# A change to a kernel

A Trainium2 kernel in raw Bass. Each change is traced through the code before it is run; then its result is given, and at the end why.

## The inputs

From the reference program:

~~~python
D_MODEL = 2048
BATCH = 1
SEQ = 256
DEPTH = 2
N_A_LAYERS = DEPTH // 2
N_B_LAYERS = DEPTH - N_A_LAYERS
SSM_WIDTH = D_MODEL // 2
SSM_GROUP = 16
SSM_GROUPS = SSM_WIDTH // SSM_GROUP
SSM_STATE = 64
DT_MIN = 0.001
DT_MAX = 0.1
N_HEADS = 16
HEAD_DIM = 128
N_KV_HEADS = 4
HEADS_PER_KV = N_HEADS // N_KV_HEADS
ATTN_WIDTH = N_HEADS * HEAD_DIM
KV_WIDTH = N_KV_HEADS * HEAD_DIM
N_BRANCH = 3
CMP_BLOCK = 32
CMP_STRIDE = 16
SEL_BLOCK = 64
N_SELECT = 16
WINDOW = 512
Q_BLOCK = 64
B_IN_WIDTH = ATTN_WIDTH * (1 + N_BRANCH) + N_BRANCH * N_HEADS
LN_EPS = 1e-5
DEEPNORM_ALPHA = (2 * DEPTH) ** 0.25
DEEPNORM_BETA = (8 * DEPTH) ** -0.25
MASK_VALUE = -1e30
FORCE_SCORE = 1e6
N_RET_HEADS = D_MODEL // (2 * HEAD_DIM)
N_NA_HEADS = D_MODEL // (2 * HEAD_DIM)
N_DIFF_HEADS = D_MODEL // (2 * HEAD_DIM)
N_X_HEADS = 4
X_HEAD_DIM = 128
N_MEM = 256
GRID_W = 64
NA_WIN_ROWS = 8
NA_WIN_COLS = 16
RET_CHUNK = 128
ATTN_BLOCK = 128
FFN_HIDDEN = -((-8 * D_MODEL) // (3 * 256)) * 256
def setup_inputs(seed=0):
    out = dict(first_inputs(seed))
    for name, value in second_inputs(seed + 1).items():
        if name != "x":
            out[name + "_2"] = value
    return out
def setup_inputs(seed=0):
    import zlib
    import numpy as np
    out = dict(_drawn_inputs(seed))
    spreads = {}
    factors = {'a_lam_re': 64.0,
     'a_lam_im': 48.056,
     'a_log_dt': 50.376,
     'a_b_re': 64.0,
     'a_b_im': 64.0,
     'a_c_re': 64.0,
     'a_c_im': 64.0,
     'a_b_glu': 8.0,
     'cmp_pos_k': 8.0,
     'cmp_pos_v': 8.0,
     'norm_xattn_g_2': 8.0,
     'norm_mem_g_2': 8.0,
     'norm_ffn_g_2': 2.766,
     'ret_out_g_2': 5.851,
     'na_q_g_2': 8.0,
     'na_k_g_2': 8.0,
     'na_rpb_2': 3.428,
     'diff_q_g_2': 7.781,
     'diff_k_g_2': 5.177,
     'lambda_k2_2': 3.317,
     'diff_out_g_2': 5.717,
     'xq_g_2': 8.0,
     'xk_g_2': 8.0}
    for name, (base, spread) in spreads.items():
        noise = np.random.default_rng([zlib.crc32(name.encode()), seed]).standard_normal(out[name].shape)
        drawn = base * np.exp(spread * noise) if base else spread * noise
        out[name] = jnp.asarray(drawn.astype(out[name].dtype))
    for name, factor in factors.items():
        out[name] = (out[name] * factor).astype(out[name].dtype)
    return out
~~~

## The kernel

This version passes the check below. Parts that the changes do not touch are left out, as marked.

~~~python
import math
from itertools import chain as join
from contextlib import ExitStack
import numpy as np
import concourse.bass as bass
from concourse import mybir
F32 = mybir.dt.float32
F32R = mybir.dt.float32r
ALU = mybir.AluOpType
ACT = mybir.ActivationFunctionType
AX_X = mybir.AxisListType.X
P = 128
D = 2048
T = 256
# ... lines 15 to 21 left out
SSM_TILES = 8
# ... lines 23 to 29 left out
BRANCHES = 3
NGATE = BRANCHES * NH
H8 = 8
GRID = 64
ROWS = T // GRID
WIN_R, WIN_C = 8, 16
RPB_R, RPB_C = 2 * WIN_R - 1, 2 * WIN_C - 1
XH = 4
FFN = 5632
FFN_T = FFN // P
FFN_PARTS = (16, 16, 12)
DEPTH = 2
ALPHA = (2 * DEPTH) ** 0.25
LN_EPS, RMS_EPS = 1e-5, 1e-6
SCALE = DH ** -0.5
NEG = -1e30
LAM_INIT = 0.8 - 0.6 * math.exp(-0.3)
ROUND = 1.5 * 2.0 ** 23
TWO_PI = 2 * math.pi
PI2_A = 6.28125
PI2_B = float(np.float32(TWO_PI - PI2_A))
PI2_C = float(np.float32(TWO_PI - PI2_A - PI2_B))
TURN = float(np.nextafter(np.float32(TWO_PI), np.float32(0)))
def alternate(steps, blocks=None, counts=()):
    for k, _ in enumerate(steps):
        for _ in range(counts[k] if k < len(counts) else 0):
            next(blocks)
def wait_past(eng, sem, value):
    if not isinstance(value, int) or value > 0:
        eng.wait_ge(sem, value)
class Chain:
    def __init__(self, eng, sem):
        self.eng, self.sem, self.n = eng, sem, 0
    def add(self, ins):
        ins.then_inc(self.sem, 1)
        self.n += 1
    def settle(self):
        self.eng.wait_ge(self.sem, self.n)
class Dense:
    def __init__(self, plan, src, kt, cols, blocks, chunks, style, iters=1, hidden=False, joined=False):
        self.src, self.kt, self.cols, self.blocks, self.style = src, kt, cols, blocks, style
        self.iters, self.body, self.hidden = iters, chunks // iters, hidden
        self.block0, self.chunk0 = plan["blocks"], plan["chunks"]
        plan["blocks"] += chunks * blocks
        plan["chunks"] += chunks
        self.joined, self.joined0 = joined, plan["joined"]
        plan["joined"] += chunks if joined else 0
        self.end = plan["chunks"]
        assert kt * cols == SLOT
        assert iters == 1 or (self.body * blocks % SLOTS == 0 and self.body % 2 == 0)
    def pair(self, c):
        return (self.chunk0 + c) % 2
    def block(self, c, b):
        return self.block0 + c * self.blocks + b
    def blocks_before(self, i, c, b):
        return i * (self.body * self.blocks) + self.block(c, b)
    def lefts(self, i, c):
        return i * self.body + (self.joined0 + c + 1)
    def pair_uses(self, i, c):
        return i * (self.body // 2) + (self.chunk0 + c) // 2
class Loose:
    def __init__(self, plan, blocks):
        self.block0, self.blocks = plan["blocks"], blocks
        plan["blocks"] += blocks
def program(nc, a, out):
    ctx = ExitStack()
    with ctx:
        def sb(name, *shape, dt=F32):
            return ctx.enter_context(nc.sbuf_tensor(name, list(shape), dt))
        def ps(name, *shape):
            return ctx.enter_context(nc.psum_tensor(name, list(shape), F32))
        def sem(name):
            return ctx.enter_context(nc.semaphore(name))
        ring = sb("ring", P, SLOTS, SLOT)
        xtok = sb("xtok", P, MT, D)
        wH = sb("wH", P, SPLIT_SLOTS, SLOT, dt=F32R)
        wL = sb("wL", P, SPLIT_SLOTS, SLOT, dt=F32R)
        act2 = sb("act2", P, FT, 2, T, dt=F32R)
        actH, actL = act2[:, :, 0, :], act2[:, :, 1, :]
        with ExitStack() as over:
            hidH = over.enter_context(nc.sbuf_tensor("hidH", [P, FFN_PARTS[0], T], F32R))
            hidL = over.enter_context(nc.sbuf_tensor("hidL", [P, FFN_PARTS[0], T], F32R))
            ffn_tmp = over.enter_context(nc.sbuf_tensor("ffn_tmp", [P, 3, 2, T], F32))
            geluL = over.enter_context(nc.sbuf_tensor("geluL", [P, 8, T], F32R))
        geluH = hidL[:, 8:16, :]
        with ExitStack() as over:
            over.enter_context(nc.sbuf_tensor("below_gates", [P, 10752], F32))
            gateH = over.enter_context(nc.sbuf_tensor("gateH", [P, FT, NGATE], F32R))
            gateL = over.enter_context(nc.sbuf_tensor("gateL", [P, FT, NGATE], F32R))
        with ExitStack() as over:
            over.enter_context(nc.sbuf_tensor("below_lows", [P, 8192], F32))
            outL = over.enter_context(nc.sbuf_tensor("outL", [P, FT, T], F32R))
        xoH, xoL = hidH[:, 8:8 + XH, :], hidH[:, 12:12 + XH, :]
        arena = sb("arena", P, 14848)
        mem_kT = sb("mem_kT", P, DEPTH, XH, T)
        mem_v = sb("mem_v", P, DEPTH, MT, XH * DH)
        score = sb("score", P, 2, 512)
        probT = sb("probT", P, 2, 512)
        ident = sb("ident", P, P)
        flip = sb("flip", P, P)
        mean_of = sb("mean_of", P, P)
        causal = sb("causal", P, MT, T)
        earlier = sb("earlier", P, MT, T)
        later = causal
        time_row = earlier[:, 0, :]
        ssm = causal[:, :, :].rearrange("p m t -> p (m t)").rearrange("p (k j) -> p k j", j=32)
        cmp_mask = sb("cmp_mask", P, MT, NCMP)
        row_ok = sb("row_ok", P, MT)
        state_half = sb("state_half", P, 2)
        group_quarter = sb("group_quarter", P, 2, 4)
        group_half = sb("group_half", P, 2)
        col_mask = sb("col_mask", P, GRID)
        ldt2 = sb("ldt2", 96, 2)
        colsA = sb("colsA", P, P)
        colsB = sb("colsB", P, P)
        colsC = sb("colsC", P, P)
        consts = sb("consts", P, 5)
        decay = sb("decay", P, 4, 16)
        lam = sb("lam", P, 8)
        gates = sb("gates", P, MT, NGATE)
        w2 = sb("w2", P, 2, P)
        cmp_hid = sb("cmp_hid", P, 2, KVH * NCMP)
        cmp_bias = sb("cmp_bias", P, 2)
        kcmpT = sb("kcmpT", P, KVH, NCMP)
        spare = sb("spare", P, KVH * DH)
        vcmp = spare[0:NCMP, :].rearrange("p (g d) -> p g d", g=KVH)
        row_factor = spare[:, 0:T]
        rpb_pad = sb("rpb_pad", H8 * RPB_R, P)
        mark = sb("mark", P, 2)
        stats = sb("stats", P, MT, 24)
        moments = sb("moments", P, MT, 2)
        mean_sq = sb("mean_sq", P, MT)
        root = sb("root", P, MT)
        rstd = sb("rstd", P, MT)
        row_sums = sb("row_sums", P, MT, 4)
        head_rms = sb("head_rms", P, 2, 4)
        q_factor = sb("q_factor", P, MT * NH)
        neg_max = sb("neg_max", P, 2, MT)
        denom = sb("denom", P, 2, MT)
        factor = sb("factor", P, 2, MT)
        rpb_dram = nc.dram_tensor("rpb_scratch", [H8 * RPB_R, P], F32, kind="Internal").ap()
        acc = ps("acc", P, 4, 512)
        psA = ps("psA", P, 2, 512)
        psB = ps("psB", P, 512)
        psC = ps("psC", P, 512)
        turn_banks = [psA[:, 0, :], psA[:, 1, :], psB[:, :], psC[:, :]]
        def area(at, *shape):
            n = int(np.prod(shape))
            v = arena[:, at:at + n]
            if len(shape) == 2:
                return v.rearrange("p (a b) -> p a b", a=shape[0])
            if len(shape) == 3:
                return v.rearrange("p (a b c) -> p a b c", a=shape[0], b=shape[1])
            return v
        hs = area(10752, MT, D)
        rowsA, rowsB, rowsC = area(8192, P), area(8320, P), area(8448, P)
        uT, zT5, glT = (area(2048 * k, 8, T) for k in range(3))
        gT = uT
        s5_sin, s5_cos = ([area(4096 + 1024 * k + 512 * c, 2, T) for k in range(2)] for c in range(2))
        s5_work = [[area(6144 + 2048 * k + 512 * c, 2, T) for c in range(4)] for k in range(2)]
        b_raw, bbar_t = area(6144, 2, 512), area(7168, 512)
        turned_bc = [area(10240, 4, P), spare[:, :].rearrange("p (a b) -> p a b", a=4)]
        wide_bc = mem_v[:, 1].rearrange("p m d -> p (m d)")[:, 0:512].rearrange("p (a b) -> p a b", a=4)
        bbar = score
        c_raw = probT
        ln_rows = area(10752, 2, D)
        ln_out = area(4608, 4, 2, T)
        kcT = area(0, KVH + 1, T)
        vcT = area(1280, KVH + 1, T)
        ksT = area(2560, KVH, T)
        kwT = area(3584, KVH, T)
        v_slc = area(4608, MT, 512)
        v_win = area(5632, MT, 512)
        qT = area(6656, NH // 2, T)
        zT = area(8704, NH // 2, T)
# ... lines 205 to 261 left out
        h_ready, y_ready, y_summed, gelu_done, glu_mixed = (
# ... lines 263 to 419 left out
        inputs_at = {id(s5_glu): (geluH, geluL), id(ab_out): (hidH, outL), id(c_out): (hidL, outL)}
# ... lines 421 to 431 left out
        HALVES = 2 * SSM_TILES
# ... lines 433 to 467 left out
        SPLITS = [(src, n, *into(H, L, first, n)) for src, n, H, L, first in (
            (gT, 8, geluH, geluL, 0), (glT, 8, actH, actL, 0), (oT, NH, actH, actL, 0), (rgT, H8, hidH, outL, 0),
            (nqT, H8, hidH, outL, H8), (dqT, NH, hidL, outL, 0))]
        S_GELU, S_GLU, S_NSA, S_RET, S_NA, S_DIF = range(6)
# ... lines 472 to 503 left out
        block = ctx.enter_context(nc.Block())
# ... lines 505 to 567 left out
        def _(pool):
# ... lines 569 to 665 left out
            for q in range(2, HALVES):
                phase(q)
                if q % 2 == 1 and q < HALVES - 1:
# ... lines 669 to 713 left out
        def _(pe):
# ... lines 715 to 835 left out
            def glu_half(c, k):
# ... lines 837 to 841 left out
                pe.wait_ge(act_l, split_steps(S_GELU) + 1 + k)
# ... lines 843 to 845 left out
                for f in range(ph.cols // P):
                    for t in range(half * k, half * (k + 1)):
                        for n, (x, w) in enumerate(((geluH, high), (geluL, high), (geluH, low))):
# ... lines 849 to 1044 left out
            def s5_outputs(q):
# ... lines 1046 to 1054 left out
                ins.then_inc(y_ready, 1)
            def s5_steps():
                for q in range(HALVES):
# ... lines 1058 to 1060 left out
                    if q + 1 < HALVES:
# ... lines 1062 to 1078 left out
            s5_outputs(HALVES - 1)
# ... lines 1080 to 1233 left out
        def _(act):
# ... lines 1235 to 1271 left out
            def split_piece(which, p):
                src, _, high, _ = SPLITS[which]
                act.activation(high[:, 4 * p:4 * p + 4, :], src[:, 4 * p:4 * p + 4, :], ACT.Identity).then_inc(act_h, 1)
            def split(which, ready=None):
                src, n, high, _ = SPLITS[which]
                for k in range(0, n, 4):
                    if ready is not None:
                        act.wait_ge(ready, k // 4 + 1)
                    act.activation(high[:, k:k + 4, :], src[:, k:k + 4, :], ACT.Identity)\
                        .then_inc(act_h, 1)
# ... lines 1282 to 1435 left out
                        n, K = u["n"], u["K"]
                        act.wait_ge(probs_turned, n + 1)
                        if n >= 2:
                            act.wait_ge(o_ready, n - 1)
                        w = min(K, P)
                        size = T + P if "causal" in u else T * -(-K // P)
                        act.copy(probT[0:w, n % 2, 0:size], psB[0:w, 0:size]).then_inc(probT_ready, 1)
            act.wait_ge(ident_made, 1)
            split_at(0)
            turn_out(TURN_X)
            def small_numbers():
                act.wait_ge(cols_turned, 1)
                act.copy(colsA[:, :], psA[:, 0, 0:P]).then_inc(cols_copied, 1)
                act.copy(colsB[:, :], psA[:, 1, 0:P]).then_inc(cols_copied, 1)
                act.copy(colsC[:, :], psB[:, 0:P]).then_inc(cols_copied, 1)
                yield
                act.wait_ge(lam_sum, 1)
                act.activation(lam[:, 2:4], psC[:, 0:2], ACT.Exp, scale=float(P)).then_inc(lam_exp, 1)
                act.wait_ge(lg_abs, 1)
                chain.add(act.activation(decay[:, 2, :], decay[:, 2, :], ACT.Exp, scale=-1.0))
                chain.settle()
                act.activation(decay[:, 2, :], decay[:, 2, :], ACT.Ln, bias=consts[:, 3:4]).then_inc(lg_ln, 1)
                chain.add(act.activation(ssm[:, 0, :], colsA[:, A_DT:A_DT + 32], ACT.Exp))
                chain.settle()
                yield
                act.wait_ge(s5_exp, 1)
                act.activation(ssm[:, 1, :], ssm[:, 1, :], ACT.Exp).then_inc(s5_exp, 1)
                yield
                act.wait_ge(s5_frac0, 1)
                act.activation(ssm[:, 4, :], ssm[:, 3, :], ACT.Sin, scale=TURN).then_inc(s5_trig0, 1)
                chain.add(act.activation(ssm[:, 5, :], ssm[:, 3, :], ACT.Abs))
                chain.settle()
                act.activation(ssm[:, 5, :], ssm[:, 5, :], ACT.Sin, scale=-TURN, bias=consts[:, 2:3])\
                    .then_inc(s5_trig0, 1)
                yield
                yield
                yield
                yield
                rms_rows(RMS_MEM, hs)
            numbers = small_numbers()
            for _ in block_steps(s5_u):
                next(numbers, None)
            def s5_trig(q):
                sin, cos = s5_sin[q % 2], s5_cos[q % 2]
                act.wait_ge(phase_ready, q + 1)
                act.activation(sin, cos, ACT.Sin, scale=TURN).then_inc(trig_ready, 1)
                chain.add(act.activation(cos, cos, ACT.Abs))
                chain.settle()
                act.activation(cos, cos, ACT.Sin, scale=-TURN, bias=consts[:, 2:3]).then_inc(trig_ready, 1)
            def s5_turned(i):
                act.wait_ge(z_turned, i + 1)
                act.copy(turned_bc[i % 2], psB[:, :].rearrange("p (a b) -> p a b", a=4)).then_inc(z_copied, 1)
            def s5_gelu(k):
                act.wait_ge(y_summed, SSM_TILES // 2 * (k + 1))
                g = gT[:, 4 * k:4 * k + 4, :]
                act.activation(g, g, ACT.Gelu_apprx_tanh).then_inc(gelu_done, 1)
            def s5_steps():
                for q in range(HALVES):
                    if q + 1 == HALVES:
                        s5_gelu(0)
                    yield
                    if q % 2 == 0 and q // 2 + 1 < SSM_TILES:
                        s5_turned(q // 2 + 1)
                    yield
                    if q + 1 < HALVES:
                        s5_trig(q + 1)
            def mem_v_out(dst):
                return lambda i, c, src: act.activation(dst[:, :, :], src, ACT.Identity)
            def mem_keep(ph, dst):
                if ph.style == "feat":
                    return block_steps(ph, lambda i, c, src: act.activation(
                        dst[:, 2 * c:2 * c + 2, :], src, ACT.Identity))
                return block_steps(ph, mem_v_out(dst) if ph is not kv_mem[-1][1] else None)
            items = join(
                block_steps(s5_z, lambda i, c, src: act.activation(
                    zT5[:, bass.ds(i * 4 + 2 * c, 2), :], src, ACT.Silu)),
                *(join(turn_steps(TURN_MEM[l], G_MEM + 16 * l), mem_keep(kv_mem[l][0], mem_kT[:, l]),
                       mem_keep(kv_mem[l][1], mem_v[:, l])) for l in range(DEPTH)))
            s5_trig(0)
            s5_turned(0)
# ... lines 1516 to 1523 stand in the diff
                    ft = 2 * c + f
                    ins = act.activation(glT[:, ft, :], src[:, f, :], ACT.Sigmoid,
                                         bias=colsA[:, A_BGLU + ft:A_BGLU + ft + 1])
                    if f == 0:
                        chain.add(ins)
                        chain.settle()
                return ins
            for c, _ in enumerate(block_steps(s5_glu, glu_gate)):
                if c == 2:
                    await_chunks(act, kv_mem[1][1])
                    act.wait_ge(glu_mixed, 1)
                    split_piece(S_GLU, 0)
            act.wait_ge(glu_mixed, 2)
            split_piece(S_GLU, 1)
            dense(s5_out)
            root_of_mean_square(LN1, 1)
            norm_out(TURN_LN1, 0)
            alternate(head_roots(norm_mem), join(*(block_steps(ph, dst) for ph, dst in zip(kv_cmp, (kcT, vcT)))),
                      MEM_FILL)
            for s, ph in enumerate(cmp_w1):
                dense(kv_slc[s], ksT[:, 2 * s:2 * s + 2, :])
                act.copy(mark[:, s:s + 1], consts[:, 0:1]).then_inc(h_made, 2 * ph.blocks)
                n = ph.block0 + ph.blocks
                split_weights(n % SLOTS, n % SPLIT_SLOTS, n - ph.blocks, 16 * (n // SLOTS + 1), n)
            for s in range(2):
                act.wait_ge(cmp_bias_ready, s + 1)
                act.activation(cmp_hid[:, s, :], psA[:, s, 0:KVH * NCMP], ACT.Gelu_apprx_tanh,
                               bias=cmp_bias[:, s:s + 1]).then_inc(cmp_hid_ready, 1)
            act.wait_ge(rows_normed, 8)
            act.wait_ge(gate_w_landed, 16)
            act.copy(gateH[:, :, :], gate_w).then_inc(gate_h, 1)
            dense(kv[0])
            act.wait_ge(gate_sum, 1)
            act.copy(gate_T, psB[0:NGATE, 0:T]).then_inc(gate_left, 1)
            dense(kv[1], kwT)
            act.wait_ge(gate_turned, 1)
            act.activation(gates[:, :, :], psB[:, 0:MT * NGATE].rearrange("p (m n) -> p m n", m=MT),
                           ACT.Sigmoid).then_inc(gate_ready, 1)
            dense(kv[2])
            dense(b_q[0], qT)
            def silu_z(k):
                def fn(i, c, src):
                    tile = 4 * i + 2 * c
                    if k > 0:
                        hh, r = divmod(k - 1, BRANCHES)
                        if r == 0:
                            act.wait_ge(o_used, nsa[hh][0][tile + 1]["group"] + 1)
                        else:
                            act.wait_ge(branch_summed, NH * hh + 8 * (r - 1) + tile + 2)
                    return act.activation(zT[:, tile:tile + 2, :], src, ACT.Silu)
                return fn
            alternate(attend(nsa_units), join(*(
                [block_steps(b_z[0][r], silu_z(r)) for r in range(BRANCHES)] + [block_steps(b_q[1], qT)] +
                [block_steps(b_z[1][r], silu_z(BRANCHES + r)) for r in range(BRANCHES)])), nsa_counts)
            act.wait_ge(branch_summed, 2 * NH)
            split(S_NSA)
            dense(b_out)
            root_of_mean_square(LN2, 1)
            norm_out(TURN_MIX[0], 1)
            def decays():
                for h in range(H8):
                    yield
                    act.wait_ge(decay_arg, h + 1)
                    act.activation(table[:, h, :], table[:, h, :], ACT.Exp).then_inc(decay_ready, 1)
            def row_square(n):
                k, m = n // MT, n % MT
                act.wait_ge(rows_normed, 8 + n + 1)
                if n >= 2:
                    act.wait_ge(row_squares, n - 1)
                act.activation(score[:, n % 2, :], xtok[:, m, k * COLS:(k + 1) * COLS], ACT.Square,
                               accum_out=row_sums[:, m, k:k + 1]).then_inc(row_squares, 1)
            for n, _ in enumerate(block_steps(ab_rq, rqT)):
                if n > 0:
                    row_square(n - 1)
            row_square(n)
            root_of_mean_square(RMS_MIX[0], 0, 1.0 / D)
            alternate(decays(), block_steps(ab_rk, rkT, RMS_MIX[0]), [1] * 8)
            dense(ab_rv)
            blocks = join(block_steps(ab_nq, nqT), block_steps(ab_nk, nkT), block_steps(ab_nv))
            for _ in range(8):
# ... lines 1604 to 1608 left out
            def gate_steps():
# ... lines 1610 to 1616 left out
                split_piece(S_RET, 0)
                split_piece(S_RET, 1)
# ... lines 1619 to 1624 left out
            for p, u in enumerate((na[3], na[7])):
                act.wait_ge(o_used, u["group"] + 1)
                split_piece(S_NA, p)
# ... lines 1628 to 1682 left out
            def dif_high(p):
                act.wait_ge(normed, norm_do[2 * p + 1]["s"] + 1)
                split_piece(S_DIF, p)
# ... lines 1686 to 1710 left out
        def _(dve):
# ... lines 1712 to 1808 left out
            def split_piece(which, p):
                src, _, high, low = SPLITS[which]
                at = slice(4 * p, 4 * p + 4)
                dve.wait_ge(act_h, split_steps(which) + p + 1)
                dve.tensor_tensor(low[:, at, :], src[:, at, :], high[:, at, :].bitcast(F32), ALU.subtract)\
                    .then_inc(act_l, 1)
            def split(which):
                src, n, high, low = SPLITS[which]
                for k in range(0, n, 4):
                    dve.wait_ge(act_h, split_steps(which) + k // 4 + 1)
                    dve.tensor_tensor(low[:, k:k + 4, :], src[:, k:k + 4, :], high[:, k:k + 4, :].bitcast(F32),
                                      ALU.subtract).then_inc(act_l, 1)
# ... lines 1821 to 2142 left out
                small(9, V(9), V(10), ALU.add)
                chain.add(dve.reciprocal(V(9), V(9)))
                chain.settle()
                small(10, V(7), re, ALU.mult)
                small(11, V(8), im, ALU.mult)
                small(10, V(10), V(11), ALU.add)
                small(12, V(10), V(9), ALU.mult)
                small(10, V(8), re, ALU.mult)
                small(11, V(7), im, ALU.mult)
                small(10, V(10), V(11), ALU.subtract)
                small(13, V(10), V(9), ALU.mult)
                yield
                s5_bbar()
                yield
                row_stats(hs, 1)
                chain.settle()
                mean_of_squares(False)
                yield
                row_scale(RMS_MEM)
                scale_rows(hs)
            def s5_bbar():
                def per_state(v):
                    return v.unsqueeze(2).to_broadcast([P, 32, GROUP])
                def wide(v):
                    return v.rearrange("p (j c) -> p j c", c=GROUP)
                dve.wait_ge(b_landed, 64)
                br, bi = wide(b_raw[:, 0, :]), wide(b_raw[:, 1, :])
                for k, (x, y, op) in enumerate(((br, bi, ALU.subtract), (bi, br, ALU.add))):
                    chain.add(dve.tensor_tensor(wide(bbar[:, k, :]), x, per_state(V(12)), ALU.mult))
                    chain.add(dve.tensor_tensor(wide(bbar_t), y, per_state(V(13)), ALU.mult))
                    chain.settle()
                    chain.add(dve.tensor_tensor(bbar[:, k, :], bbar[:, k, :], bbar_t, op))
                    chain.settle()
                dve.engine_nop().then_inc(bbar_ready, 1)
            numbers = small_numbers()
            for _ in keep_steps(s5_u, uT):
                next(numbers, None)
            for _ in numbers:
                pass
            def s5_sum(i):
                dve.wait_ge(y_ready, 2 * i + 2)
                dve.scalar_tensor_tensor(out=gT[:, i, :], in0=uT[:, i, :], scalar=colsA[:, A_D + i:A_D + i + 1],
                                         in1=psC[:, (i % 2) * T:(i % 2 + 1) * T], op0=ALU.mult, op1=ALU.add)\
                    .then_inc(y_summed, 1)
            def s5_steps():
                for q in range(HALVES):
                    i, j0 = s5_pair(q)
                    sin, cos = s5_sin[q % 2], s5_cos[q % 2]
                    gr, t2, gi, t1 = s5_work[q % 2]
                    bur, bui = psA[:, :, 0:T], psA[:, :, T:2 * T]
                    if q >= 2:
                        dve.wait_ge(y_ready, q - 1)
                    dve.wait_ge(bu_ready, q + 1)
                    dve.wait_ge(trig_ready, 2 * q + 2)
                    dve.tensor_tensor(gr, bur, cos, ALU.mult).then_inc(bu_read, 1)
                    dve.tensor_tensor(t1, bui, sin, ALU.mult).then_inc(bu_read, 1)
                    dve.tensor_tensor(gi, bui, cos, ALU.mult).then_inc(bu_read, 1)
                    dve.tensor_tensor(t2, bur, sin, ALU.mult).then_inc(bu_read, 1)
                    dve.wait_ge(bu_read, 4 * q + 4)
                    chain.add(dve.tensor_tensor(gr, gr, t1, ALU.add))
                    chain.add(dve.tensor_tensor(gi, gi, t2, ALU.subtract))
                    yield
                    chain.settle()
                    for k in range(2):
                        mag = ssm[:, 1, 4 * i + j0 + k:4 * i + j0 + k + 1].to_broadcast([P, T])
                        for g in (gr, gi):
                            chain.add(dve.tensor_tensor_scan(g[:, k, :], mag, g[:, k, :], 0.0, ALU.mult, ALU.add))
                    if q >= 2 and q % 2 == 0:
                        s5_sum(q // 2 - 1)
                    chain.settle()
                    dve.scalar_tensor_tensor(out=t2, in0=gi, scalar=-1.0, in1=sin, op0=ALU.mult, op1=ALU.mult)\
                        .then_inc(h_ready, 1)
                    dve.tensor_tensor(t1, gi, cos, ALU.mult).then_inc(h_ready, 1)
                    dve.wait_ge(h_ready, 4 * q + 2)
                    dve.tensor_tensor(gi, gr, sin, ALU.mult).then_inc(h_ready, 1)
                    dve.wait_ge(h_ready, 4 * q + 3)
                    dve.tensor_tensor(gr, gr, cos, ALU.mult).then_inc(h_ready, 1)
                    yield
            items = join(block_steps(s5_z), *(join(turn_steps(TURN_MEM[l], G_MEM + 16 * l),
                                                   *(block_steps(ph) for ph in kv_mem[l])) for l in range(DEPTH)))
# ... lines 2223 to 2230 stand in the diff
                chain.add(dve.tensor_tensor(x, x, gT[:, 2 * c:2 * c + 2, :], ALU.mult))
                chain.settle()
                ins = dve.tensor_tensor(x, x, zT5[:, 2 * c:2 * c + 2, :], ALU.mult)
                if c % 2 == 0:
                    chain.add(ins)
                    chain.settle()
                else:
                    ins.then_inc(glu_mixed, 1)
                if c == 2:
                    split_piece(S_GLU, 0)
            split_piece(S_GLU, 1)
            residual(s5_out, ALPHA)
            layer_norm(LN1, 0, TURN_LN1)
            rest = rest_of_norm(0)
            for s, x in enumerate((kcT, vcT)):
                dve.memset(x[:, KVH, BLOCK:T], 0.0).then_inc(pos_ready, 1)
                dve.tensor_copy(x[:, KVH, 0:BLOCK], colsC[:, BLOCK * s:BLOCK * (s + 1)]).then_inc(pos_ready, 1)
            alternate(head_norm(norm_mem), join(*(keep_steps(ph, dst) for ph, dst in zip(kv_cmp, (kcT, vcT)))),
                      MEM_FILL)
            for s, ph in enumerate(cmp_w1):
                keep(kv_slc[s], ksT[:, 2 * s:2 * s + 2, :])
                n = ph.block0 + ph.blocks
                dve.wait_ge(h_made, 2 * n)
                dve.engine_nop().then_inc(l_made, 2 * ph.blocks)
                split_weights(n % SLOTS, n % SPLIT_SLOTS, n)
                for _ in range(D // COLS):
                    next(rest)
            for s, ph in enumerate(cmp_w1):
                dve.wait_ge(blocks_done, ph.block0 + ph.blocks)
                dve.tensor_copy(cmp_bias[:, s:s + 1], psA[:, s, KVH * NCMP:KVH * NCMP + 1])\
                    .then_inc(cmp_bias_ready, 1)
            dve.wait_ge(gate_h, 1)
            dve.tensor_tensor(gateL[:, :, :], gate_w, gateH[:, :, :].bitcast(F32), ALU.subtract).then_inc(gate_l, 1)
            keep(kv[0], v_slc)
            dve.wait_ge(gate_left, 1)
            dve.tensor_tensor(gate_T, gate_T, psB[0:NGATE, T:2 * T], ALU.add).then_inc(gate_added, 1)
            dve.wait_ge(cmp_out, 1)
            dve.tensor_copy(kcmpT[:, :, :], psC[:, 0:KVH * NCMP].rearrange("p (g n) -> p g n", g=KVH))\
                .then_inc(cmp_ready, 1)
            keep(kv[1], kwT)
            dve.wait_ge(gate_ready, 1)
            for m in range(MT):
                dve.tensor_scalar(gates[:, m, 0:NH], gates[:, m, 0:NH], row_ok[:, m:m + 1], None, ALU.mult)\
                    .then_inc(gate_ready, 1)
            dve.wait_ge(cmp_out, 2)
            dve.tensor_copy(vcmp[:, :, :], psC[0:NCMP, :].rearrange("p (g n) -> p g n", g=KVH))\
                .then_inc(cmp_ready, 1)
            dve.wait_ge(gate_ready, 3)
            keep(kv[2], v_win)
            keep(b_q[0], qT)
            dve.wait_ge(causal_made, 1)
            alternate(attend(nsa_units), join(*(
                [block_steps(ph) for ph in b_z[0]] + [keep_steps(b_q[1], qT)] +
                [block_steps(ph) for ph in b_z[1]])), nsa_counts)
            dve.wait_ge(branch_summed, 2 * NH)
            split(S_NSA)
            residual(b_out, ALPHA)
            layer_norm(LN2, 1, TURN_MIX[0])
            rest = rest_of_norm(1)
            for _ in beside(keep_steps(ab_rq, rqT), rest):
                pass
            dve.wait_ge(row_squares, 8)
            dve.tensor_reduce(mean_sq[:, :], row_sums[:, :, :], AX_X, ALU.add).then_inc(ms_ready, 1)
            def decays():
                for h in range(H8):
                    d = table[:, h, :]
                    chain.add(dve.tensor_scalar(d, later[:, :, :].rearrange("p m t -> p (m t)"),
                                                decay[:, 3, h:h + 1], None, ALU.mult))
                    chain.settle()
                    dve.scalar_tensor_tensor(out=d, in0=earlier[:, :, :].rearrange("p m t -> p (m t)"),
                                             scalar=decay[:, 3, 8 + h:9 + h], in1=d, op0=ALU.mult,
                                             op1=ALU.add).then_inc(decay_arg, 1)
                    yield
            def scale_queries():
                yield
                await_chunks(dve, ab_rq)
                for k in range(2):
                    q = rqT[:, 4 * k:4 * k + 4, :]
                    dve.tensor_tensor(q, q, row_factor.unsqueeze(1).to_broadcast([P, 4, T]), ALU.mult)\
                        .then_inc(rq_scaled, 1)
# ... lines 2311 to 2357 left out
            split_piece(S_RET, 0)
            split_piece(S_RET, 1)
            dve.wait_ge(o_used, na[-1]["group"] + 1)
            split_piece(S_NA, 0)
            split_piece(S_NA, 1)
# ... lines 2363 to 2442 left out
            def dif_norms():
# ... lines 2444 to 2449 left out
                for h in (0, 2):
                    if h == 2:
                        split_piece(S_DIF, 0)
# ... lines 2453 to 2462 left out
                split_piece(S_DIF, 1)
                yield
                split_piece(S_DIF, 2)
# ... lines 2466 to 2468 left out
                split_piece(S_DIF, 3)
# ... lines 2470 to 2497 left out
~~~

## The check

Each version is built for the chip and then run in the instruction-level simulator with its race detector on. The run must end, and the outputs must be finite and agree with the reference within bounds. A version can fail by a data race, a semaphore race, a deadlock, NaN or inf, wrong values, a read of memory that it has not written, or a refusal by the build. The simulator fills memory that was never written with NaN and refuses most reads of bytes that still belong to an earlier tile.

## Change 1, to the kernel above

~~~diff
--- before.py
+++ after.py
@@ -1516,8 +1516,11 @@
             next(items)
             alternate(s5_steps(), items, S5_FILL)
             next(items)
+            act.wait_ge(gelu_done, 1)
+            split_piece(S_GELU, 0)
             s5_gelu(1)
-            split(S_GELU, gelu_done)
+            act.wait_ge(gelu_done, 2)
+            split_piece(S_GELU, 1)
             drain_chunk(act, kv_mem[1][1], 0, 0, mem_v_out(mem_v[:, 1]))
             def glu_gate(i, c, src):
                 for f in range(2):
@@ -2223,8 +2226,9 @@
             next(items)
             alternate(s5_steps(), items, S5_FILL)
             next(items)
+            split_piece(S_GELU, 0)
             s5_sum(SSM_TILES - 1)
-            split(S_GELU)
+            split_piece(S_GELU, 1)
             for c, _ in enumerate(block_steps(s5_glu)):
                 x = glT[:, 2 * c:2 * c + 2, :]
                 await_chunk(dve, s5_glu, c)
~~~

### Trace

1. The diff, hunk by hunk.
 - Hunk 1, ACT: `split(S_GELU, gelu_done)` becomes two `split_piece` calls with their own waits. Piece 0 moves ahead of `s5_gelu(1)`. It touches `gT`, `geluH`, `gelu_done` and `act_h`.
 - Hunk 2, DVE: `split(S_GELU)` becomes two `split_piece` calls. Piece 0 moves ahead of `s5_sum(SSM_TILES - 1)`. It touches `gT`, `geluH`, `geluL`, `act_h` and `act_l`.

2. Are the counts kept? The old ACT `split` ran k=0 and k=4, waiting `gelu_done` 1 and 2 and adding one to `act_h` each time. The new pieces use `4 * p:4 * p + 4` for p=0,1, with the same waits and increments. DVE waits for `act_h` at `split_steps + 1` and `+ 2`, as before, and adds to `act_l` twice. PE's `glu_half` wait, `split_steps(S_GELU) + 1 + k`, still matches. Operands and dtypes are the same as in `split`.

3. Does a cycle arise? DVE piece 0 needs ACT piece 0, which needs `gelu_done` 1. `s5_gelu(0)` needs `y_summed >= 4`. In DVE's `s5_steps`, q=2,4,...,14 issue `s5_sum(0)` to `s5_sum(6)`, so four sums exist before DVE's new wait. `s5_gelu(1)` needs `y_summed >= 8`, from `s5_sum(7)`, which now follows DVE piece 0; ACT piece 0 is already ahead of `s5_gelu(1)`. The printed edges contain no cycle.

4. Is the data of piece 0 ready? `gT[:, 0:4]` is `uT` in place, words 0..1024. `s5_gelu(0)` rewrites it and signals `gelu_done` on completion; the new wait for 1 covers the ACT read. DVE reads after `act_h`, which follows that. `s5_sum(7)` writes tile 7, outside 0:4. This closes.

5. Where do the destinations lie? `hidH`, `hidL`, `ffn_tmp` and `geluL` are allocated in an inner `ExitStack` and released before `arena = sb("arena", P, 14848)`, so they alias the arena from its base. The sizes in words are: `hidH` 16*256 = 4096, at 0; `hidL` at 4096..8192; `ffn_tmp` 3*2*256 = 1536, at 8192..9728; `geluL` 8*256 = 2048, at 9728..11776. `geluH = hidL[:, 8:16]` is 6144..8192. Piece 0 is therefore `geluH` 6144..7168 and `geluL` 9728..10752.

6. Who else uses those words? `s5_work[k][c]` starts at 6144 + 2048k + 512c and holds 512 words.
 - `s5_work[0][0:2]` is 6144..7168: `gr` and `t2` of even q.
 - `s5_work[1][3]` is 8192 + 1536 = 9728..10240: `t1` of odd q, including q=15.
 - `turned_bc[0]` is 10240..10752, for even i, last i=6 (q=12,13).

7. Is `turned_bc[0]` finished? At q=15 DVE does `dve.wait_ge(y_ready, q - 1)`, that is 14, so `s5_outputs(12)` and `s5_outputs(13)` are done before DVE piece 0. That part closes.

8. Is `t1` of q=15 finished? DVE writes it with `dve.tensor_tensor(t1, bui, sin, ALU.mult)` and finally `dve.tensor_tensor(t1, gi, cos, ALU.mult).then_inc(h_ready, 1)`. The four `h_ready` products are the rotated state handed to PE, whose `s5_outputs(q)` ends in `ins.then_inc(y_ready, 1)`; the reading lines are left out. The last call, `s5_outputs(HALVES - 1)`, brings `y_ready` to 16. DVE's only printed wait for 16 is in `s5_sum(7)`: `dve.wait_ge(y_ready, 2 * i + 2)`. Piece 0 now stands ahead of it and subtracts into 9728..10752. Its own wait is only for `act_h`.

9. Could `act_h` carry the order? ACT piece 0 waits for `gelu_done` 1, hence `y_summed` 4, hence `y_ready` 8 from `s5_sum(3)`. Before the change, `s5_gelu(1)` preceded the split and demanded `y_summed` 8, hence `y_ready` 16; that edge is lost. The remaining candidate is the preceding `next(items)` on ACT and DVE: it orders the write only if a PE chunk issued after `s5_outputs(15)` is awaited there. PE's sequence around that call is left out. The printed waits supply no such edge. The Trainium skill says engines run in parallel and synchronise only through semaphores.

10. Does `geluH` piece 0 have the same defect? ACT writes 6144..7168 over `gr` and `t2` of q=14, for which PE must reach `y_ready` 15. The proven floor through `gelu_done` is only 8. Drained chunks may raise it, on lines left out. This is a second possible race.

11. Pieces 1 follow `s5_gelu(1)` and `s5_sum(7)`, so `y_ready` 16 covers them.

12. Weighing: counts, data and progress hold. The chief fault is DVE's early `geluL` write over `t1` of q=15 with no printed wait for PE's last outputs; ACT's write over q=14 buffers ranks next. Wrong sums could follow, but the race detector would meet the unordered access first. The forecast is a data race, with the hidden PE order as the remaining doubt.

Verdict before the run: it fails with a data race (chance of passing: 14 in 100).

### Result

The version failed with a data race.

~~~text
RaceCondition: Single-core race (core 0)
WRITE(hidL) without proper synchronization with prior op READ(arena) which is PE instruction #1629, but this WRITE is only synchronized with PE instructions through #1628.
Prior Instruction I-3473 :  PE Matmult wait:S[s5_y_summed]>=6 out=[dt.float32@psC_set+256:[[512, 32], [1, 256]]] in=[dt.float32@arena_set+6144:[[14848, 128], [1, 256]], dt.float32@spare_set+256:[[512, 128], [1, 32]]] start_tensor_calc=True stop_tensor_calc=False tile_size=(128, 32) tile_position=(0, 0) 
Current Instruction I-23663 : ACT Activation wait:S[s5_gelu_done]>=1 out=[dt.float32r@hidL_set+2048:[[4096, 128], [1, 1024]]] in=[dt.float32@arena_set:[[14848, 128], [1, 1024]], 0, 1, 0] func=ActivationFunctionType.Identity  update:S[activation_highs_made]++1
~~~

## Trying a fix

Step 10 found it: ACT's `geluH` piece 0 (`hidL_set+2048`, arena 6144) overwrites `gr` of q=14, still read by PE #1629; ACT is ordered only through #1628. One ACT wait for `y_ready` 16 also cures step 8's `t1` race, because DVE follows through `act_h`.

~~~diff
--- before.py
+++ after.py
@@ -1518,4 +1518,5 @@
             next(items)
             act.wait_ge(gelu_done, 1)
+            act.wait_ge(y_ready, HALVES)
             split_piece(S_GELU, 0)
             s5_gelu(1)
~~~

`y_ready` reaches 16 only after the last `s5_outputs`, so PE's reads of q=14 and q=15 precede both piece 0 writes. No new cycle should arise: `s5_gelu(1)` already needed that count through `y_summed` 8 at the same place, and DVE had its wait in `s5_sum(7)`. The counts stay unchanged. The remaining risk is a reader of the same words on left-out lines, which is small. Chance of passing: 91 in 100.

The patched version passed the check.

The pass bears out the ACT race and its cure: the wait stands ahead of the reported write. It does not prove the `t1` race, which no run reported and whose PE reads are on left-out lines. For ACT's own words 15 would do; 16 also serves DVE through `act_h`. Given up is ACT's overlap with the outputs of q=15; piece 0 still precedes `s5_gelu(1)`. The patched version was not run on a chip.

## Why change 1 failed

A write into aliased words has to be ordered after every reader of the old contents; the code's aliasing gives this, and the Trainium skill states that engines synchronise only through semaphores. Before the change `s5_gelu(1)` supplied that order, through `y_summed` 8 and `s5_sum(7)`, ahead of both pieces. A chip could overwrite operands before PE reads them; no chip run shows it.

The trace in hindsight. Step 9 decided it by finding the lost `y_ready` 16 edge; step 10 has the reported pair. Step 12 calls DVE's `geluL` write "the chief fault" and ranks ACT's next, which the run does not bear out: the reported write is ACT's, and `act_h` puts it ahead of DVE's. Steps 9 and 10 left hidden lines open; for ACT's write the message settles that they did not cover the reader. The `t1` race of step 8 was not reported, so whether hidden lines ordered DVE's write in the failing version stays open.

To carry over. When a write is moved ahead of a stage whose wait also proved that another engine had finished, map the destination's words to every earlier reader and writer of them, under any name, and check that the remaining waits order the write after each.
